# A change to a kernel

A Trainium2 kernel in raw Bass. Each change is traced through the code before it is run; then its result is given, and at the end why.

## The inputs

From the reference program:

~~~python
D_MODEL = 1024
BATCH = 1
SEQ = 256
DEPTH = 1
HEAD_DIM = 64
N_HEADS_MOBA = 8
N_HEADS_RWKV = 8
W_MOBA = N_HEADS_MOBA * HEAD_DIM
W_RWKV = N_HEADS_RWKV * HEAD_DIM
MOBA_BLOCK = 256
MOBA_TOPK = 3
Q_CHUNK = 32
NUM_BUCKETS = 32
MAX_DISTANCE = 1024
D_FF = 2816
DECAY_LORA = 64
AAA_LORA = 64
GATE_LORA = 160
RMS_EPS = 1e-6
GN_EPS = HEAD_DIM * 1e-5
IN_COLS = 3 * W_MOBA + 3 * W_RWKV + 2 * D_MODEL
kernel_name = "hybrid_moba_rwkv7_macaron"
_drawn_inputs = setup_inputs
def setup_inputs(seed: int = 0) -> dict:
    key = jax.random.key(seed)
    ks = iter(jax.random.split(key, 48))
    L, D = DEPTH, D_MODEL
    nrm = lambda shape, s: s * jax.random.normal(next(ks), shape, jnp.float32)
    uni = lambda shape, lo, hi: jax.random.uniform(next(ks), shape, jnp.float32, lo, hi)
    return {
        "x": jax.random.normal(next(ks), (BATCH, SEQ, D), jnp.float32),
        "rel_bias": nrm((NUM_BUCKETS, N_HEADS_MOBA), 0.1),
        "norm_ffn1": 1.0 + nrm((L, D), 0.05),
        "ffn1_gate": _dense(next(ks), (L, D, D_FF), D),
        "ffn1_up": _dense(next(ks), (L, D, D_FF), D),
        "ffn1_down": _dense(next(ks), (L, D_FF, D), D_FF),
        "norm_mix": 1.0 + nrm((L, D), 0.05),
        "w_in": _dense(next(ks), (L, D, IN_COLS), D),
        "mix_rkv": uni((L, 3, W_RWKV), 0.0, 1.0),
        "mix_wag": uni((L, 3, D), 0.0, 1.0),
        "w_lora_a": _dense(next(ks), (L, D, DECAY_LORA), D),
        "w_lora_b": _dense(next(ks), (L, DECAY_LORA, W_RWKV), DECAY_LORA, 0.1),
        "w0": uni((L, W_RWKV), -6.5, -1.5),
        "a_lora_a": _dense(next(ks), (L, D, AAA_LORA), D),
        "a_lora_b": _dense(next(ks), (L, AAA_LORA, W_RWKV), AAA_LORA, 0.1),
        "a0": nrm((L, W_RWKV), 0.1),
        "g_lora_a": _dense(next(ks), (L, D, GATE_LORA), D),
        "g_lora_b": _dense(next(ks), (L, GATE_LORA, W_RWKV), GATE_LORA),
        "k_k": 0.85 + nrm((L, W_RWKV), 0.05),
        "k_a": 1.0 + nrm((L, W_RWKV), 0.05),
        "r_k": nrm((L, N_HEADS_RWKV, HEAD_DIM), 0.1),
        "ln_x_w": 1.0 + nrm((L, W_RWKV), 0.05),
        "ln_x_b": nrm((L, W_RWKV), 0.02),
        "proj_a": _dense(next(ks), (L, W_MOBA, D), W_MOBA),
        "proj_b": _dense(next(ks), (L, W_RWKV, D), W_RWKV),
        "w_out": _dense(next(ks), (L, D, D), D),
        "norm_ffn2": 1.0 + nrm((L, D), 0.05),
        "ffn2_gate": _dense(next(ks), (L, D, D_FF), D),
        "ffn2_up": _dense(next(ks), (L, D, D_FF), D),
        "ffn2_down": _dense(next(ks), (L, D_FF, D), D_FF),
        "norm_final": 1.0 + nrm((D,), 0.05),
    }
def setup_inputs(seed=0):
    import zlib
    import numpy as np
    out = dict(_drawn_inputs(seed))
    spreads = {}
    factors = {'rel_bias': 6.669,
     'w_lora_a': 8.0,
     'w_lora_b': 8.0,
     'a_lora_a': 4.762,
     'a_lora_b': 4.783,
     'a0': 4.563,
     'k_k': 5.559,
     'k_a': 3.994,
     'ln_x_w': 4.118,
     'ln_x_b': 8.0,
     'norm_ffn2': 2.935}
    for name, (base, spread) in spreads.items():
        noise = np.random.default_rng([zlib.crc32(name.encode()), seed]).standard_normal(out[name].shape)
        drawn = base * np.exp(spread * noise) if base else spread * noise
        out[name] = __import__('jax').numpy.asarray(drawn.astype(out[name].dtype))
    for name, factor in factors.items():
        out[name] = (out[name] * factor).astype(out[name].dtype)
    return out
~~~

## The kernel

This version passes the check below. Parts that the changes do not touch are left out, as marked.

~~~python
from contextlib import ExitStack
import concourse.bass as bass
from concourse import mybir
import numpy as np
F32 = mybir.dt.float32
F32R = mybir.dt.float32r
ALU = mybir.AluOpType
ACT = mybir.ActivationFunctionType
P = 128
T = 256
D = 1024
KD = D // P
FF = 2816
FT = FF // P
W = 256
H = 8
HD = 64
WM = H * HD
HT = WM // P
C = 64
NCH = T // C
DL, AL, GL = 64, 64, 160
NB, MAXD = 32, 1024
# ... lines 24 to 30 stand in the diff
N_DOWN1 = N_FFN1 + 2 * FF // W
N_RKV = N_DOWN1 + NDOWN
# ... lines 33 to 35 left out
N_PROJ = N_GATE + 2 * D // W
N_OUT = N_PROJ + D // W
# ... lines 38 to 40 left out
VECS = {}
# ... lines 42 to 44 left out
    VECS[_name] = (sum(c for _, c in VECS.values()), _cols)
NVEC = sum(c for _, c in VECS.values())
# ... lines 47 to 51 left out
C_NEG = C_HOT + 384
C_ALL = C_NEG + 384
def shape_constants():
# ... lines 55 to 76 left out
    bucket = np.where(n < exact, n, np.minimum(large, NB - 1))
    c[:NB, C_HOT:C_HOT + 384] = np.arange(NB)[:, None] == bucket[None, :]
# ... lines 79 to 91 stand in the diff
ab_ready v_ready kc_ready
s_done logits negmax exp_done prob_ready pt_done pt_ready pv_done ya_hi ya_lo
# ... lines 94 to 101 left out
def trunk(nc, A, consts, out):
    bias_dram = nc.dram_tensor("bias_rows", (H, 384), F32, kind="Internal").ap()
    with ExitStack() as ctx:
        def sb(name, shape, dt=F32, scope=ctx):
            return scope.enter_context(nc.sbuf_tensor(name, shape, dt))
        sg = {n: ctx.enter_context(nc.semaphore(n)) for n in SIGNALS}
        w_landed = [ctx.enter_context(nc.semaphore(f"w_landed{i}")) for i in range(2)]
        bank = [ctx.enter_context(nc.psum_tensor(f"bank{i}", [P, 512], F32)) for i in range(8)]
        raw = [sb(f"w_raw{i}", [P, KD, W]) for i in range(2)]
        whi = [sb(f"w_hi{i}", [P, KD, W], F32R) for i in range(2)]
        wlo = [sb(f"w_lo{i}", [P, KD, W], F32R) for i in range(2)]
# ... lines 113 to 125 stand in the diff
            x_tok = sb("x_tok", [P, 2, D], scope=sc)
            vec_rows = sb("vec_rows", [NVEC, P], scope=sc)
            rel = sb("rel", [NB, H], scope=sc)
        with ExitStack() as sc:
            h_f = sb("h_f", [P, KD, T], scope=sc)
            hhi_f = sb("hhi_f", [P, KD, T], F32R, scope=sc)
            hlo_f = sb("hlo_f", [P, KD, T], F32R, scope=sc)
            silu = sb("silu", [P, 2, T], scope=sc)
            prod = sb("prod", [P, 2, T], scope=sc)
            hid_hi = sb("hid_hi_t", [P, FT, T], F32R, scope=sc)
            hid_lo = sb("hid_lo_t", [P, FT, T], F32R, scope=sc)
            out_tok = sb("out_tok", [P, 2, D], scope=sc)
        with ExitStack() as mix:
            def mb(name, shape, dt=F32, scope=mix):
                return sb(name, shape, dt, scope)
            r = mb("r", [P, HT, T])
            k = mb("k", [P, HT, T])
# ... lines 143 to 149 left out
            AR = mb("AR", [P, 2, HT, T])
            kt = mb("kt", [P, HT, T])
            gg = mb("gg", [P, HT, T])
            gates = mb("gates", [P, 2 * KD, T])
# ... lines 154 to 158 left out
            xa0, xa1 = gates[:, 0:KD], gates[:, KD:2 * KD]
            diff = AR[:, :, :, :].rearrange("p a j t -> p (a j) t")
# ... lines 161 to 163 left out
            with ExitStack() as sc:
                h_m = mb("h_m", [P, KD, T + 1], scope=sc)
                hhi_m = mb("hhi_m", [P, KD, T], F32R, scope=sc)
                hlo_m = mb("hlo_m", [P, KD, T], F32R, scope=sc)
                rkv = mb("rkv", [P, 3 * HT, T + 1], scope=sc)
# ... lines 169 to 175 left out
                flat = aa[:].rearrange("p j t -> p (j t)")
# ... lines 177 to 179 left out
                flat = gg[:].rearrange("p j t -> p (j t)")
                lgB0, lgB1 = flat[:, 0:WM], flat[0:GL - P, WM:2 * WM]
                qk = mb("qk", [P, 2 * HT, T], scope=sc)
                va = mb("va", [P, 2, WM], scope=sc)
# ... lines 184 to 189 left out
            with ExitStack() as sc:
# ... lines 191 to 193 left out
                NR = mb("NR", [P, H, 2, P], scope=sc)
                KK = mb("KK", [P, H, 2, P], scope=sc)
# ... lines 196 to 200 left out
                AX = mb("AX", [P, 2, H, P], scope=sc)
                AS = IU
            with ExitStack() as sc:
                ybhi = mb("ybhi", [P, HT, T], F32R, scope=sc)
                yblo = mb("yblo", [P, HT, T], F32R, scope=sc)
                pa = mb("pa", [P, 2, T], scope=sc)
# ... lines 207 to 212 stand in the diff
        up_w = [A["ffn1_up"][0].rearrange("(c p) f -> p c f", p=P),
# ... lines 214 to 224 left out
        def _(sp):
            def load(n, half, slot, src, kts=KD, first=0):
# ... lines 227 to 236 stand in the diff
                    load(2 * i + base + 1, None, 1, up_w[f][:, :, bass.ts(i, W)])
                with sp.Fori(0, D // W // 2) as jp:
                    for t in range(6):
                        k0 = sum(KS[:t % 3])
                        load(6 * jp + (down + t), None, t % 2,
                             down_w[f][:, k0:k0 + KS[t % 3], bass.ds(jp * (2 * W) + (t // 3) * W, W)], KS[t % 3])
                if f == 0:
# ... lines 244 to 254 left out
                    with sp.Fori(0, D // W // 2) as i:
                        for s in range(2):
                            cols = bass.ds(i * (2 * W) + s * W, W)
                            sp.wait_ge(sg["lo_ready"], 2 * i + N_PROJ + s - 1)
                            sp.dma_start(raw[s][:, 0:HT], proj_w[0][:, :, cols]).then_inc(w_landed[s], 16)
                            sp.dma_start(raw[s][:, HT:2 * HT], proj_w[1][:, :, cols]).then_inc(w_landed[s], 16)
# ... lines 261 to 285 stand in the diff
            for t, name in ((lwB, "w_lora_b"), (laB, "a_lora_b")):
                pool.dma_start(t, A[name][0]).then_inc(sg["lora_in"], 16)
            pool.dma_start(lgB0, A["g_lora_b"][0][0:P]).then_inc(sg["lora_in"], 16)
            pool.dma_start(lgB1, A["g_lora_b"][0][P:GL]).then_inc(sg["lora_in"], 16)
            nc.gpsimd.memset(one[:], 0.0).then_inc(sg["pads_zero"], 1)
            nc.gpsimd.memset(dec[:, :, 0:1], 0.0).then_inc(sg["pads_zero"], 1)
# ... lines 292 to 298 stand in the diff
                for c in range(KD):
                    nc.gpsimd.tensor_scalar(dst[:, c], diff[:, c], v("mix_wag", which * KD + c), None,
                                            ALU.mult).then_inc(signal, 1)
# ... lines 302 to 313 stand in the diff
                act.wait_ge(w_landed[slot], 16 * half)
                if not isinstance(n, int) or n >= 2:
                    act.wait_ge(sg["multiplied"], n - 1)
# ... lines 317 to 382 stand in the diff
            act.wait_ge(sg["ta_done"], 1)
            nc.scalar.activation(tas[:], bank[3][0:AL, 0:T], ACT.Copy).then_inc(sg["ta_ready"], 1)
# ... lines 385 to 393 left out
            nc.scalar.activation(dec[:, :, 1:C + 1], tmp[:].rearrange("p j (q c) -> p (j q) c", c=C), ACT.Exp,
# ... lines 395 to 406 stand in the diff
                    act.wait_ge(sg["decay_ready"], 1)
                    nc.scalar.activation(tmp[:], kkn[:], ACT.Square).then_inc(sg["kk_sq"], 1)
# ... lines 409 to 412 left out
                if c == 9:
                    act.wait_ge(sg["kk_ss"], 1)
                    for j in range(2):
                        nc.scalar.activation(tmp[:, 2 * j:2 * j + 2],
                                             bank[2 + j][:].rearrange("p (m t) -> p m t", m=2),
                                             ACT.Sqrt).then_inc(sg["kk_norm"], 1)
                if c == 10:
                    act.wait_ge(sg["g_done"], 1)
                    for j in range(2):
# ... lines 422 to 427 stand in the diff
                                     ACT.Copy).then_inc(sg["bias_ready"], 1)
# ... lines 429 to 445 left out
            for q in range(4):
                act.wait_ge(sg["vt_done"], 2 * q + 1)
                arr = (vt, None, bct, kct)[q]
                dst = AX[:, 0, :, 0:HD] if arr is None else arr[:, 0].rearrange("p (h n) -> p h n", n=HD)
# ... lines 450 to 479 left out
            nc.scalar.activation(ybhi[:], kt[:], ACT.Copy).then_inc(sg["yb_hi"], 1)
            for c in range(4):
                act.wait_ge(sg["merged"], c + 1)
# ... lines 483 to 498 stand in the diff
            def link(ins):
                chain[0] += 1
                ins.then_inc(sg["dve_chain"], 1)
                dve.wait_ge(sg["dve_chain"], chain[0])
            def lo(n, slot, kts=KD):
# ... lines 504 to 531 stand in the diff
                                            hid_hi[:, bass.ds(i * 2, 2)].bitcast(F32),
# ... lines 533 to 577 stand in the diff
                link(nc.vector.tensor_tensor(kt[:], src[:, :, 0:T], src[:, :, 1:T + 1], ALU.subtract))
                for j in range(HT):
                    last = nc.vector.scalar_tensor_tensor(out=dst[:, j], in0=kt[:, j], scalar=v("mix_rkv", which * HT + j),
                                                          in1=src[:, j, 1:T + 1], op0=ALU.mult, op1=ALU.add)
# ... lines 582 to 589 stand in the diff
                    shift_mix(1, k, 4)
# ... lines 591 to 682 left out
            for J in range(2):
# ... lines 684 to 722 left out
                for c in range(2):
                    src = bank[6 + c][:].rearrange("p (a j n) -> p a j n", a=2, j=HT)
# ... lines 725 to 753 left out
            dve.wait_ge(sg["g_ready"], 2)
# ... lines 755 to 760 stand in the diff
                link(nc.vector.tensor_tensor(pa[:], gates[:, 2 * c:2 * c + 2], bank2(b), ALU.mult))
                link(nc.vector.tensor_tensor(mg[:, 2 * c:2 * c + 2], gates[:, KD + 2 * c:KD + 2 * c + 2], bank2(b + 1),
                                             ALU.mult))
                nc.vector.tensor_tensor(mg[:, 2 * c:2 * c + 2], mg[:, 2 * c:2 * c + 2], pa[:],
                                        ALU.add).then_inc(sg["merged"], 1)
                dve.wait_ge(sg["m_hi"], c + 1)
                nc.vector.tensor_tensor(mlo[:, 2 * c:2 * c + 2], mg[:, 2 * c:2 * c + 2],
# ... lines 768 to 786 stand in the diff
            def part(dst, lhsT, rhs, start=False):
                return mm(dst, lhsT, rhs, start=start, stop=True, skip_group_check=True)
            def three(dst, slot, k_, cols, xh, xl, start, stop):
# ... lines 790 to 815 stand in the diff
                with pe.Fori(1, NG) as i:
                    chunk(i, 0)
                    chunk(i, 1)
                with pe.Fori(0, D // W // 2) as jp:
                    for t in range(6):
# ... lines 821 to 827 stand in the diff
                            for c in range(KS[part_]):
                                last = three(bank[2 + m][:, 0:T], s, c, slice(m * P, (m + 1) * P),
                                             hid_hi[:, k0 + c], hid_lo[:, k0 + c],
                                             k0 + c == 0, k0 + c == FT - 1)
# ... lines 832 to 840 stand in the diff
                                                   x_tok[:, j, (2 * q + c) * P:(2 * q + c + 1) * P], ident)
# ... lines 842 to 852 stand in the diff
                    pe.wait_ge(sg["mix_taken"], c - 1)
                columns(bank[s], s, hhi_m, hlo_m, q).then_inc(sg["multiplied"], 1)
# ... lines 855 to 862 left out
                return last
# ... lines 864 to 870 stand in the diff
                last = part(bank[6 + j // 2][:, (j % 2) * T:(j % 2 + 1) * T], lwB[:, j * P:(j + 1) * P], tws[:],
# ... lines 872 to 891 left out
            for j in range(HT):
                dst = bank[4 + j // 2][:, (j % 2) * T:(j % 2 + 1) * T]
# ... lines 894 to 1079 left out
            for c in range(4):
                pe.wait_ge(sg["lo_ready"], N_OUT + c + 1)
# ... lines 1082 to 1096 stand in the diff
        "ffn2_down", "norm_final")
def kernel(**inputs):
# ... lines 1099 to 1107 left out
    consts = nc.dram_tensor("in_consts", (P, C_ALL), F32, kind="ExternalInput").ap()
# ... lines 1109 to 1112 left out
~~~

## The check

Each version is built for the chip and then run in the instruction-level simulator with its race detector on. The run must end, and the outputs must be finite and agree with the reference within bounds. A version can fail by a data race, a semaphore race, a deadlock, NaN or inf, wrong values, a read of memory that it has not written, or a refusal by the build. The simulator fills memory that was never written with NaN and refuses most reads of bytes that still belong to an earlier tile.

## Change 1, to the kernel above

~~~diff
--- before.py
+++ after.py
@@ -24,7 +24,7 @@
 RMS_EPS = 1e-6
 GN_EPS = HD * 1e-5
 NEG = -1e30
-KS = (8, 8, 6)
+KS = (7, 7, 8)
 NDOWN = len(KS) * D // W
 EXP_HALF = float(np.exp(-0.5))
 N_FFN1 = 0
@@ -79,13 +79,13 @@
     c[:H, C_NEG:C_NEG + 384] = np.where(dist < 0, NEG, 0.0)[None, :]
     return c
 SIGNALS = """
-x_in vec_in const_in vecT x_T x_loaded vec_ready
+x_in0 x_in1 vec_in ident_in const_in vecT x_T x_loaded vec_ready
 hi_ready lo_ready multiplied
-squares mean_sq rms_ready rstd_ready h_ready hhi_ready hlo_ready
-silu_done hid_prod hid_hi hid_lo down_first x_ffn_even x_ffn_odd
+sq_one sq_sum mean_sq rms_ready rstd_ready gained hhi_ready hlo_ready h_ready
+gate_taken up_taken silu_done hid_prod hid_hi hid_lo down_first x_ffn_even x_ffn_odd
 bias_row bias_row_sb bias_out bias_in bias_flip bias_ready
 lora_in pads_zero h_diff xw_ready xa_ready xg_ready
-mix_taken
+mix_taken gate_sigmoid
 tw_done ta_done tg_done tw_ready ta_ready tg_ready
 z_done a_done g_done sig_w a_ready g_ready decay_ready scan_inputs
 dve_chain kk_sq_in kk_sq kk_ss kk_norm rkk_ready rkk_sum bonus_done
@@ -113,13 +113,15 @@
         x = sb("x", [P, KD, T])
         cst = sb("cst", [P, C_ALL])
         vec = sb("vec", [P, NVEC])
-        rms = sb("rms", [P, T])
-        rstd = sb("rstd", [P, T])
+        sq = sb("sq", [P, 2, T])
+        sqsum = sb("sqsum", [P, 2, T])
+        rstd = sb("rstd", [P, T + 2])
         bias_sb = sb("bias_sb", [H, 384])
         idle = sb("idle", [P, 2])
         def mat(name):
             return cst[:, CCOL[name]:CCOL[name] + P]
         ident, flip = mat("ident"), mat("flip")
+        rstd2 = rstd[:, 0:T].unsqueeze(1).to_broadcast([P, 2, T])
         def v(name, i):
             return vec[:, VECS[name][0] + i:VECS[name][0] + i + 1]
         with ExitStack() as sc:
@@ -207,6 +209,8 @@
                 mg = mb("mg", [P, KD, T], scope=sc)
                 mhi = mb("mhi", [P, KD, T], F32R, scope=sc)
                 mlo = mb("mlo", [P, KD, T], F32R, scope=sc)
+        h_m1 = h_m[:, :, 1:T + 1]
+        FINAL = ((0, 1), (5, 6))
         yy = r
         gate_w = [A["ffn1_gate"][0].rearrange("(c p) f -> p c f", p=P),
                   A["ffn2_gate"][0].rearrange("(c p) f -> p c f", p=P)]
@@ -227,10 +231,15 @@
                 if not isinstance(n, int) or n >= 2:
                     sp.wait_ge(sg["lo_ready"], n - 1)
                 sp.dma_start(raw[slot][:, first:first + kts], src).then_inc(w_landed[slot], 16)
-            sp.dma_start(x_tok[:], A["x"][0].rearrange("(j p) d -> p j d", p=P)).then_inc(sg["x_in"], 16)
-            sp.dma_start(cst[:], consts).then_inc(sg["const_in"], 16)
+            xs = A["x"][0].rearrange("(j p) d -> p j d", p=P)
+            sp.dma_start(cst[:, 0:P], consts[:, 0:P]).then_inc(sg["ident_in"], 16)
+            for half in range(2):
+                ds = slice(half * D // 2, (half + 1) * D // 2)
+                sp.dma_start(x_tok[:, :, ds], xs[:, :, ds]).then_inc(sg[f"x_in{half}"], 16)
             for f, base, down in FFN:
                 load(base, base // 2, 0, gate_w[f][:, :, 0:W])
+                if f == 0:
+                    sp.dma_start(cst[:, P:C_ALL], consts[:, P:C_ALL]).then_inc(sg["const_in"], 16)
                 load(base + 1, base // 2, 1, up_w[f][:, :, 0:W])
                 with sp.Fori(1, NG) as i:
                     load(2 * i + base, None, 0, gate_w[f][:, :, bass.ts(i, W)])
@@ -261,25 +270,36 @@
                     with sp.Fori(0, D // W // 2) as i:
                         for s in range(2):
                             load(2 * i + N_OUT + s, None, s, w_out[:, :, bass.ds(i * (2 * W) + s * W, W)])
-            sp.wait_ge(sg["final_copied"], 2)
-            sp.wait_ge(sg["final_copied_act"], 2)
-            sp.dma_start(out[0].rearrange("(j p) d -> p j d", p=P), out_tok[:]).then_inc(sg["out_stored"], 16)
-            sp.wait_ge(sg["out_stored"], 16)
+            os = out[0].rearrange("(j p) d -> p j d", p=P)
+            for g in range(2):
+                for j in range(2):
+                    sp.wait_ge((sg["final_copied"], sg["final_copied_act"])[j], g + 1)
+                    ds = slice(g * D // 2, (g + 1) * D // 2)
+                    sp.dma_start(os[:, j, ds], out_tok[:, j, ds]).then_inc(sg["out_stored"], 16)
+            sp.wait_ge(sg["out_stored"], 4 * 16)
         def landings(n):
             return n // 2 + 1 + max(0, min(n // 2, N_OUT // 2 - 1) - N_PROJ // 2 + 1)
         EXTRA2 = landings(N_FFN2) - (N_FFN2 // 2 + 1)
         @block.gpsimd
         def _(pool):
-            row = 0
-            for name, (at, cols) in VECS.items():
-                src = A[name]
-                flat = {1: "d -> d", 2: "l d -> (l d)", 3: "l a d -> (l a d)"}[len(src.shape)]
-                src = (src if len(src.shape) == 1 else src.rearrange(flat)).rearrange("(c p) -> c p", p=P)
-                pool.dma_start(vec_rows[at:at + cols, :], src).then_inc(sg["vec_in"], 16)
-            pool.dma_start(rel[:], A["rel_bias"]).then_inc(sg["vec_in"], 16)
+            def squares(q, signal, first, step):
+                for c in range(4):
+                    pool.wait_ge(signal, first + c * step)
+                    pair = x[:, 2 * c:2 * c + 2]
+                    if c == 0:
+                        if q:
+                            pool.wait_ge(sg["mean_sq"], q)
+                        nc.gpsimd.tensor_tensor(sqsum[:], pair, pair, ALU.mult).then_inc(sg["sq_sum"], 1)
+                    else:
+                        pool.wait_ge(sg["sq_sum"], 4 * q + c)
+                        nc.gpsimd.tensor_tensor(sq[:], pair, pair, ALU.mult).then_inc(sg["sq_one"], 1)
+                        pool.wait_ge(sg["sq_one"], 3 * q + c)
+                        nc.gpsimd.tensor_tensor(sqsum[:], sqsum[:], sq[:], ALU.add).then_inc(sg["sq_sum"], 1)
+            squares(0, sg["x_loaded"], 1, 1)
             pool.wait_ge(sg["bias_row_sb"], 1)
             pool.dma_start(bias_dram, bias_sb[:]).then_inc(sg["bias_out"], 16)
             pool.wait_ge(sg["bias_out"], 16)
+            squares(1, sg["x_ffn_odd"], 2, 1)
             pool.wait_ge(sg["x_ffn_odd"], 1 + KD // 2)
             for t, name in ((lwA, "w_lora_a"), (laA, "a_lora_a"), (lgA[:], "g_lora_a")):
                 pool.dma_start(t, A[name][0].rearrange("(c p) n -> p c n", p=P)).then_inc(sg["lora_in"], 16)
@@ -292,7 +312,7 @@
             nc.gpsimd.memset(rkv[:, :, 0:1], 0.0).then_inc(sg["pads_zero"], 1)
             pool.wait_ge(sg["pads_zero"], 3)
             nc.gpsimd.memset(one[:, :, 0:1], 1.0).then_inc(sg["pads_zero"], 1)
-            pool.wait_ge(sg["h_ready"], 2 * KD)
+            pool.wait_ge(sg["h_ready"], 1)
             nc.gpsimd.tensor_tensor(diff, h_m[:, :, 0:T], h_m[:, :, 1:T + 1], ALU.subtract).then_inc(sg["h_diff"], 1)
             pool.wait_ge(sg["h_diff"], 1)
             def mixed(which, dst, signal):
@@ -302,12 +322,13 @@
                 pool.wait_ge(signal, KD)
                 nc.gpsimd.tensor_tensor(dst, dst, h_m[:, :, 1:T + 1], ALU.add).then_inc(signal, 1)
             mixed(0, xa0, sg["xw_ready"])
-            mixed(1, xa1, sg["xa_ready"])
             pool.wait_ge(sg["tw_done"], 1)
             mixed(2, xa0, sg["xg_ready"])
             pool.wait_ge(sg["multiplied"], N_PROJ)
             pool.wait_ge(sg["xg_ready"], KD + 1)
             pool.dma_start(bias_w[:], bass.AP(bias_dram.tensor, 0, [[1, P], [384, H], [1, T]])).then_inc(sg["bias_in"], 16)
+            squares(2, sg["x_mix"], 1, 1)
+            squares(3, sg["x_ffn_odd"], 2 + KD // 2, 1)
         @block.scalar
         def _(act):
             def hi(n, half, slot, kts=KD):
@@ -317,66 +338,60 @@
                 nc.scalar.activation(whi[slot][:, 0:kts], raw[slot][:, 0:kts], ACT.Copy).then_inc(sg["hi_ready"], 1)
             def hi_at(n, kts=KD):
                 hi(n, landings(n), n % 2, kts)
-            def norm(q, h, hview, split=None):
-                for j in range(4):
-                    nc.scalar.activation(hview[:, 2 * j:2 * j + 2], x[:, 2 * j:2 * j + 2],
-                                         ACT.Square).then_inc(sg["squares"], 1)
+            def rms_root(q, cols=slice(0, T + 2)):
                 act.wait_ge(sg["mean_sq"], q + 1)
-                nc.scalar.activation(rms[:], bank[4][:, 0:T], ACT.Sqrt,
+                nc.scalar.activation(rstd[:, cols], bank[4][:, cols], ACT.Sqrt,
                                      bias=cst[:, C_EPS:C_EPS + 1]).then_inc(sg["rms_ready"], 1)
-                if split is not None:
-                    for j in range(4):
-                        act.wait_ge(sg["h_ready"], q * KD + 2 * j + 2)
-                        nc.scalar.activation(split[:, 2 * j:2 * j + 2], hview[:, 2 * j:2 * j + 2],
-                                             ACT.Copy).then_inc(sg["hhi_ready"], 1)
+            def h_hi(q, j, src, dst):
+                act.wait_ge(sg["gained"], q * KD + 2 * j + 2)
+                nc.scalar.activation(dst[:, 2 * j:2 * j + 2], src[:, 2 * j:2 * j + 2],
+                                     ACT.Copy).then_inc(sg["hhi_ready"], 1)
             def ffn(f, base, down):
                 extra = EXTRA2 if f else 0
                 g0 = NG * f
                 def body(i, nexts):
-                    act.wait_ge(sg["multiplied"], i * 2 + (base + 1))
-                    if not isinstance(i, int) or i + g0 > 0:
-                        act.wait_ge(sg["hid_prod"], i + g0)
-                    nc.scalar.activation(silu[:], bank[0][:], ACT.Silu).then_inc(sg["silu_done"], 1)
+                    act.wait_ge(sg["gate_taken"], i + (g0 + 1))
+                    nc.scalar.activation(silu[:], silu[:], ACT.Silu).then_inc(sg["silu_done"], 1)
                     nexts[0]()
                     nexts[1]()
                     act.wait_ge(sg["hid_prod"], i + (g0 + 1))
                     nc.scalar.activation(hid_hi[:, bass.ds(i * 2, 2)], prod[:], ACT.Copy).then_inc(sg["hid_hi"], 1)
                 def nexts(i):
                     return [lambda s=s: hi(2 * i + (base + 2 + s), i + (base // 2 + 2 + extra), s) for s in range(2)]
+                rms_root(2 * f)
                 body(0, nexts(0))
                 with act.Fori(1, NG - 1) as i:
                     body(i, nexts(i))
                 body(NG - 1, [lambda s=s: hi(down + s, down // 2 + 1 + extra, s) for s in range(2)])
-                def down_pair(jp, steps):
-                    for t in range(2, 2 + steps):
-                        hi(6 * jp + (down + t), 3 * jp + (down // 2 + t // 2 + 1 + extra), t % 2, KS[t % 3])
-                if f == 0:
-                    with act.Fori(0, 2) as jp:
-                        down_pair(jp, 6)
-                else:
-                    down_pair(0, 6)
-                    down_pair(1, 4)
-            act.wait_ge(sg["vecT"], 1)
-            nc.scalar.activation(vec[:], bank[7][:, 0:NVEC], ACT.Copy).then_inc(sg["vec_ready"], 1)
+                for s in range(NDOWN):
+                    if s == NDOWN - 1 and f == 0:
+                        h_hi(1, 3, h_m1, hhi_m)
+                    if s + 2 < NDOWN:
+                        hi(down + s + 2, (down + s + 2) // 2 + 1 + extra, s % 2, KS[(s + 2) % 3])
+                    elif f == 0:
+                        hi(down + s + 2, (down + s + 2) // 2 + 1, s % 2)
+                    if s % 3 == 2 and s < NDOWN - 1 and f == 0:
+                        h_hi(1, s // 3, h_m1, hhi_m)
+            for name, (at, cols) in VECS.items():
+                src = A[name]
+                flat = {1: "d -> d", 2: "l d -> (l d)", 3: "l a d -> (l a d)"}[len(src.shape)]
+                src = (src if len(src.shape) == 1 else src.rearrange(flat)).rearrange("(c p) -> c p", p=P)
+                act.dma_start(vec_rows[at:at + cols, :], src).then_inc(sg["vec_in"], 16)
+            act.dma_start(rel[:], A["rel_bias"]).then_inc(sg["vec_in"], 16)
             for q in range(4):
                 act.wait_ge(sg["x_T"], q + 1)
                 nc.scalar.activation(x[:, 2 * q:2 * q + 2], bank[q][:].rearrange("p (c t) -> p c t", c=2),
                                      ACT.Copy).then_inc(sg["x_loaded"], 1)
-            act.wait_ge(sg["x_loaded"], 4)
-            norm(0, h_f, h_f, hhi_f)
+            act.wait_ge(sg["vecT"], 1)
+            nc.scalar.activation(vec[:], bank[7][:, 0:NVEC], ACT.Copy).then_inc(sg["vec_ready"], 1)
             hi_at(0)
+            for j in range(4):
+                h_hi(0, j, h_f, hhi_f)
             hi_at(1)
             ffn(0, N_FFN1, N_DOWN1)
-            act.wait_ge(sg["x_ffn_odd"], 1 + KD // 2)
-            norm(1, h_m, h_m[:, :, 1:T + 1], hhi_m)
-            def take(c, slot, dst, func=ACT.Copy, scale=1.0):
-                act.wait_ge(sg["multiplied"], N_RKV + c + 1)
-                nc.scalar.activation(dst, bank[slot][:].rearrange("p (m t) -> p m t", m=2), func,
-                                     scale=scale).then_inc(sg["mix_taken"], 1)
             n = N_RKV
-            act.wait_ge(sg["pads_zero"], 4)
+            rms_root(1)
             for c in range(6):
-                take(c, c % 2, rkv[:, 2 * c:2 * c + 2, 1:T + 1])
                 hi_at(n + c + 2)
             act.wait_ge(sg["tw_done"], 1)
             nc.scalar.activation(tws[:], bank[2][0:DL, 0:T], ACT.Tanh).then_inc(sg["tw_ready"], 1)
@@ -395,12 +410,6 @@
                                  scale=-EXP_HALF).then_inc(sg["decay_ready"], 1)
             for c in range(6, 20):
                 n = N_RKV + c
-                if c < 10:
-                    take(c, c % 2, qk[:, 2 * (c - 6):2 * (c - 6) + 2], scale=HD ** -0.5 if c < 8 else 1.0)
-                elif c < 12:
-                    take(c, c % 2, va[:, :, (c - 10) * W:(c - 9) * W])
-                else:
-                    take(c, c % 2, gates[:, 2 * (c - 12):2 * (c - 12) + 2], ACT.Sigmoid)
                 hi_at(n + 2)
                 if c == 7:
                     act.wait_ge(sg["kk_sq_in"], 1)
@@ -422,6 +431,10 @@
                         nc.scalar.activation(gg[:, 2 * j:2 * j + 2],
                                              bank[4 + j][:].rearrange("p (m t) -> p m t", m=2),
                                              ACT.Copy).then_inc(sg["g_ready"], 1)
+                if c >= 12:
+                    act.wait_ge(sg["mix_taken"], c + 1)
+                    gate = gates[:, 2 * (c - 12):2 * (c - 12) + 2]
+                    nc.scalar.activation(gate, gate, ACT.Sigmoid).then_inc(sg["gate_sigmoid"], 1)
             act.wait_ge(sg["bias_flip"], 1)
             for q in range(4):
                 nc.scalar.activation(bias[:, 2 * q:2 * q + 2], bank[2 + q][:].rearrange("p (h t) -> p h t", h=2),
@@ -483,16 +496,18 @@
                 nc.scalar.activation(mhi[:, 2 * c:2 * c + 2], mg[:, 2 * c:2 * c + 2], ACT.Copy).then_inc(sg["m_hi"], 1)
                 hi_at(N_PROJ + c + 2)
             for c in range(4):
+                if c == 3:
+                    h_hi(2, c, h_f, hhi_f)
                 hi_at(N_OUT + c + 2)
-            act.wait_ge(sg["x_mix"], 4)
-            norm(2, h_f, h_f, hhi_f)
+                if c < 3:
+                    h_hi(2, c, h_f, hhi_f)
             ffn(1, N_FFN2, N_DOWN2)
-            act.wait_ge(sg["x_ffn_odd"], 1 + KD)
-            norm(3, h_f, h_f)
-            for q in (1, 3):
-                act.wait_ge(sg["final_T"], q + 1)
-                nc.scalar.activation(out_tok[:, q // 2, (q % 2) * 512:(q % 2 + 1) * 512], bank[q][:],
-                                     ACT.Copy).then_inc(sg["final_copied_act"], 1)
+            rms_root(3, slice(T, T + 2))
+            act.wait_ge(sg["rstd_ready"], 4)
+            act.wait_ge(sg["final_T"], 2)
+            for g in range(2):
+                nc.scalar.activation(out_tok[:, 1, g * 512:(g + 1) * 512], bank[FINAL[g][1]][:], ACT.Identity,
+                                     scale=rstd[:, T + 1:T + 2]).then_inc(sg["final_copied_act"], 1)
         @block.vector
         def _(dve):
             chain = [0]
@@ -504,28 +519,36 @@
                 dve.wait_ge(sg["hi_ready"], n + 1)
                 nc.vector.tensor_tensor(wlo[slot][:, 0:kts], raw[slot][:, 0:kts],
                                         whi[slot][:, 0:kts].bitcast(F32), ALU.subtract).then_inc(sg["lo_ready"], 1)
-            def norm(q, gain, hview, split=None):
+            GAINS = ("norm_ffn1", "norm_mix", "norm_ffn2", "norm_final")
+            def gain(q, j, dst):
+                for m in range(2):
+                    nc.vector.tensor_scalar(dst[:, 2 * j + m], x[:, 2 * j + m], v(GAINS[q], 2 * j + m), None,
+                                            ALU.mult).then_inc(sg["gained"], 1)
+            def h_lo(q, j, src, hh, hl):
+                dve.wait_ge(sg["hhi_ready"], 4 * q + j + 1)
+                nc.vector.tensor_tensor(hl[:, 2 * j:2 * j + 2], src[:, 2 * j:2 * j + 2],
+                                        hh[:, 2 * j:2 * j + 2].bitcast(F32), ALU.subtract).then_inc(sg["hlo_ready"], 1)
+            def inverse_rms(q, cols=slice(0, T + 2)):
                 dve.wait_ge(sg["rms_ready"], q + 1)
-                link(nc.vector.reciprocal(rstd[:], rms[:]))
-                for c in range(KD):
-                    nc.vector.scalar_tensor_tensor(out=hview[:, c], in0=x[:, c], scalar=v(gain, c), in1=rstd[:],
-                                                   op0=ALU.mult, op1=ALU.mult).then_inc(sg["h_ready"], 1)
-                if split is not None:
-                    for j in range(4):
-                        dve.wait_ge(sg["hhi_ready"], 4 * q + j + 1)
-                        nc.vector.tensor_tensor(split[1][:, 2 * j:2 * j + 2], hview[:, 2 * j:2 * j + 2],
-                                                split[0][:, 2 * j:2 * j + 2].bitcast(F32),
-                                                ALU.subtract).then_inc(sg["hlo_ready"], 1)
+                nc.vector.reciprocal(rstd[:, cols], rstd[:, cols]).then_inc(sg["rstd_ready"], 1)
+                dve.wait_ge(sg["rstd_ready"], q + 1)
             def ffn(f, base, down):
                 g0 = NG * f
                 def body(i, nexts):
+                    dve.wait_ge(sg["multiplied"], i * 2 + (base + 1))
+                    if not isinstance(i, int) or i + g0 > 0:
+                        dve.wait_ge(sg["hid_prod"], i + g0)
+                    nc.vector.tensor_tensor(silu[:], bank[0][:].rearrange("p (m t) -> p m t", m=2), rstd2,
+                                            ALU.mult).then_inc(sg["gate_taken"], 1)
                     nexts[0]()
                     dve.wait_ge(sg["multiplied"], i * 2 + (base + 2))
-                    dve.wait_ge(sg["silu_done"], i + (g0 + 1))
                     if not isinstance(i, int) or i + g0 > 0:
                         dve.wait_ge(sg["hid_lo"], i + g0)
-                    nc.vector.tensor_tensor(prod[:], silu[:], bank[1][:].rearrange("p (m t) -> p m t", m=2),
-                                            ALU.mult).then_inc(sg["hid_prod"], 1)
+                    nc.vector.tensor_tensor(prod[:], bank[1][:].rearrange("p (m t) -> p m t", m=2), rstd2,
+                                            ALU.mult).then_inc(sg["up_taken"], 1)
+                    dve.wait_ge(sg["up_taken"], i + (g0 + 1))
+                    dve.wait_ge(sg["silu_done"], i + (g0 + 1))
+                    nc.vector.tensor_tensor(prod[:], silu[:], prod[:], ALU.mult).then_inc(sg["hid_prod"], 1)
                     nexts[1]()
                     dve.wait_ge(sg["hid_hi"], i + (g0 + 1))
                     nc.vector.tensor_tensor(hid_lo[:, bass.ds(i * 2, 2)], prod[:],
@@ -533,45 +556,66 @@
                                             ALU.subtract).then_inc(sg["hid_lo"], 1)
                 def nexts(i):
                     return [lambda s=s: lo(2 * i + (base + 2 + s), s) for s in range(2)]
+                inverse_rms(2 * f)
                 body(0, nexts(0))
                 with dve.Fori(1, NG - 1) as i:
                     body(i, nexts(i))
                 body(NG - 1, [lambda s=s: lo(down + s, s) for s in range(2)])
-                def add_down(jp, half, m):
-                    if m == 0:
-                        dve.wait_ge(sg["down_first"], 2 * jp + (half + f * (D // W) + 1))
-                    else:
-                        dve.wait_ge(sg["multiplied"], 6 * jp + (down + 3 * half + 3))
-                    xt = x[:, bass.ds(4 * jp + (2 * half + m), 1)].rearrange("p a t -> p (a t)")
-                    nc.vector.scalar_tensor_tensor(out=xt, in0=bank[2 + m][:, 0:T], scalar=0.5, in1=xt,
-                                                   op0=ALU.mult, op1=ALU.add)\
-                        .then_inc((sg["x_ffn_even"], sg["x_ffn_odd"])[m], 1)
-                def down_pair(jp, steps):
-                    for t in range(6):
-                        if t < steps:
-                            lo(6 * jp + (down + t + 2), t % 2, KS[(t + 2) % 3])
-                        if t % 3 == 1:
-                            add_down(jp, t // 3, 0)
-                            add_down(jp, t // 3, 1)
-                if f == 0:
-                    with dve.Fori(0, 2) as jp:
-                        down_pair(jp, 6)
-                else:
-                    down_pair(0, 6)
-                    down_pair(1, 4)
+                q, hv = 2 * f + 1, (h_m1, h_f)[f]
+                for s in range(NDOWN):
+                    j = s // 3
+                    if s == NDOWN - 1 and f == 0:
+                        h_lo(q, j, hv, hhi_m, hlo_m)
+                    if s + 2 < NDOWN or f == 0:
+                        lo(down + s + 2, s % 2, KS[(s + 2) % 3] if s + 2 < NDOWN else KD)
+                    if s % 3 == 1:
+                        for m in range(2):
+                            if m == 0:
+                                dve.wait_ge(sg["down_first"], j + f * (D // W) + 1)
+                            else:
+                                dve.wait_ge(sg["multiplied"], down + 3 * j + 3)
+                            nc.vector.scalar_tensor_tensor(out=x[:, 2 * j + m], in0=bank[2 + m][:, 0:T], scalar=0.5,
+                                                           in1=x[:, 2 * j + m], op0=ALU.mult, op1=ALU.add)\
+                                .then_inc((sg["x_ffn_even"], sg["x_ffn_odd"])[m], 1)
+                        for signal in ("x_ffn_even", "x_ffn_odd"):
+                            dve.wait_ge(sg[signal], j + f * (D // W) + 2)
+                        gain(q, j, hv)
+                    if s % 3 == 2 and s < NDOWN - 1 and f == 0:
+                        h_lo(q, j, hv, hhi_m, hlo_m)
             nc.vector.memset(idle[:, 0:1], 0.0).then_inc(sg["x_ffn_even"], 1)
             nc.vector.memset(idle[:, 1:2], 0.0).then_inc(sg["x_ffn_odd"], 1)
+            dve.wait_ge(sg["vec_ready"], 1)
+            for j in range(4):
+                dve.wait_ge(sg["x_loaded"], j + 1)
+                gain(0, j, h_f)
+            lo(0, 0)
+            for j in range(4):
+                h_lo(0, j, h_f, hhi_f, hlo_f)
             dve.wait_ge(sg["bias_row"], 1)
             nc.vector.tensor_tensor(bias_sb[:], bank[6][0:H, 0:384], cst[0:H, C_NEG:C_NEG + 384],
                                     ALU.add).then_inc(sg["bias_row_sb"], 1)
-            dve.wait_ge(sg["vec_ready"], 1)
-            norm(0, "norm_ffn1", h_f, (hhi_f, hlo_f))
-            lo(0, 0)
             lo(1, 1)
             ffn(0, N_FFN1, N_DOWN1)
-            dve.wait_ge(sg["x_ffn_odd"], 1 + KD // 2)
             link(nc.vector.memset(h_m[:, :, 0:1], 0.0))
-            norm(1, "norm_mix", h_m[:, :, 1:T + 1], (hhi_m, hlo_m))
+            inverse_rms(1)
+            dve.wait_ge(sg["hlo_ready"], 8)
+            nc.vector.tensor_tensor(h_m1, h_m1, rstd[:, 0:T].unsqueeze(1).to_broadcast([P, KD, T]),
+                                    ALU.mult).then_inc(sg["h_ready"], 1)
+            def take(c):
+                dve.wait_ge(sg["multiplied"], N_RKV + c + 1)
+                src = bank[c % 2][:].rearrange("p (m t) -> p m t", m=2)
+                if c in (10, 11):
+                    for j in range(2):
+                        last = nc.vector.tensor_scalar(va[:, j, (c - 10) * W:(c - 9) * W], src[:, j],
+                                                       rstd[:, T + j:T + j + 1], None, ALU.mult)
+                elif c in (6, 7):
+                    last = nc.vector.scalar_tensor_tensor(out=qk[:, 2 * (c - 6):2 * (c - 6) + 2], in0=src,
+                                                          scalar=HD ** -0.5, in1=rstd2, op0=ALU.mult, op1=ALU.mult)
+                else:
+                    dst = (rkv[:, 2 * c:2 * c + 2, 1:T + 1] if c < 6 else qk[:, 2 * (c - 6):2 * (c - 6) + 2] if c < 10
+                           else gates[:, 2 * (c - 12):2 * (c - 12) + 2])
+                    last = nc.vector.tensor_tensor(dst, src, rstd2, ALU.mult)
+                last.then_inc(sg["mix_taken"], 1)
             def shift_mix(which, dst, chunk):
                 dve.wait_ge(sg["mix_taken"], chunk)
                 src = rkv[:, which * HT:(which + 1) * HT]
@@ -582,8 +626,16 @@
                 link(last)
             view = lambda t: t[:].rearrange("p j (q c) -> p (j q) c", c=C)
             bank2 = lambda i: bank[i][:].rearrange("p (m t) -> p m t", m=2)
+            dve.wait_ge(sg["pads_zero"], 4)
             for c in range(20):
+                take(c)
                 lo(N_RKV + c + 2, c % 2)
+                if c == 2:
+                    dve.wait_ge(sg["h_diff"], 1)
+                    for i in range(KD):
+                        nc.vector.scalar_tensor_tensor(out=xa1[:, i], in0=diff[:, i], scalar=v("mix_wag", KD + i),
+                                                       in1=h_m1[:, i], op0=ALU.mult,
+                                                       op1=ALU.add).then_inc(sg["xa_ready"], 1)
                 if c == 1:
                     shift_mix(0, r, 2)
                 if c == 3:
@@ -755,6 +807,7 @@
             nc.vector.tensor_tensor(kt[:], yy[:], gg[:], ALU.mult).then_inc(sg["yb_ready"], 1)
             dve.wait_ge(sg["yb_hi"], 1)
             nc.vector.tensor_tensor(yblo[:], kt[:], ybhi[:].bitcast(F32), ALU.subtract).then_inc(sg["yb_lo"], 1)
+            dve.wait_ge(sg["gate_sigmoid"], 8)
             for c in range(4):
                 dve.wait_ge(sg["multiplied"], N_PROJ + c + 1)
                 b = 2 * (c % 2)
@@ -768,19 +821,22 @@
                                         mhi[:, 2 * c:2 * c + 2].bitcast(F32), ALU.subtract).then_inc(sg["m_lo"], 1)
                 lo(N_PROJ + c + 2, c % 2)
             for c in range(4):
-                lo(N_OUT + c + 2, c % 2)
                 dve.wait_ge(sg["multiplied"], N_OUT + c + 1)
                 nc.vector.tensor_tensor(x[:, 2 * c:2 * c + 2], x[:, 2 * c:2 * c + 2], bank2(4 + c % 2),
                                         ALU.add).then_inc(sg["x_mix"], 1)
-            dve.wait_ge(sg["x_mix"], 4)
-            norm(2, "norm_ffn2", h_f, (hhi_f, hlo_f))
+                dve.wait_ge(sg["x_mix"], c + 1)
+                gain(2, c, h_f)
+                if c == 3:
+                    h_lo(2, c, h_f, hhi_f, hlo_f)
+                lo(N_OUT + c + 2, c % 2)
+                if c < 3:
+                    h_lo(2, c, h_f, hhi_f, hlo_f)
             ffn(1, N_FFN2, N_DOWN2)
-            dve.wait_ge(sg["x_ffn_odd"], 1 + KD)
-            norm(3, "norm_final", h_f)
-            for q in (0, 2):
-                dve.wait_ge(sg["final_T"], q + 1)
-                nc.vector.tensor_copy(out_tok[:, q // 2, (q % 2) * 512:(q % 2 + 1) * 512], bank[q][:])\
-                    .then_inc(sg["final_copied"], 1)
+            inverse_rms(3, slice(T, T + 2))
+            dve.wait_ge(sg["final_T"], 2)
+            for g in range(2):
+                nc.vector.tensor_scalar(out_tok[:, 0, g * 512:(g + 1) * 512], bank[FINAL[g][0]][:],
+                                        rstd[:, T:T + 1], None, ALU.mult).then_inc(sg["final_copied"], 1)
         @block.tensor
         def _(pe):
             mm = nc.tensor.matmul
@@ -790,26 +846,32 @@
                 mm(dst, whi[slot][:, k_, cols], xl, start=start, stop=False)
                 mm(dst, wlo[slot][:, k_, cols], xh, start=False, stop=False)
                 return mm(dst, whi[slot][:, k_, cols], xh, start=False, stop=stop)
+            def mean_square(q, cols=True):
+                pe.wait_ge(sg["sq_sum"], 4 * q + 4)
+                if cols:
+                    for a in range(2):
+                        part(bank[4][:, 0:T], mat("mean_d"), sqsum[:, a], a == 0)
+                for j in range(2):
+                    for a in range(2):
+                        last = part(bank[4][:, T + j:T + j + 1], sqsum[:, a, j * P:(j + 1) * P],
+                                    mat("mean_d")[:, 0:1], not cols and a + j == 0)
+                last.then_inc(sg["mean_sq"], 1)
             def columns(dst, slot, hh, hl, q=None, ks=range(KD)):
                 for m in range(2):
+                    if q is not None and m == 1:
+                        mean_square(q)
                     for c in ks:
                         if q is not None and m == 0 and c % 2 == 0:
                             pe.wait_ge(sg["hlo_ready"], 4 * q + c // 2 + 1)
                         last = three(dst[:, m * T:(m + 1) * T], slot, c, slice(m * P, (m + 1) * P),
                                      hh[:, c], hl[:, c], c == ks[0], c == ks[-1])
                 return last
-            def norm(q, hview):
-                for c in range(KD):
-                    if c % 2 == 0:
-                        pe.wait_ge(sg["squares"], 4 * q + c // 2 + 1)
-                    last = mm(bank[4][:, 0:T], mat("mean_d"), hview[:, c], start=c == 0, stop=c == KD - 1)
-                last.then_inc(sg["mean_sq"], 1)
             def ffn(f, base, down, q):
                 g0 = NG * f
                 def chunk(i, s, q_=None):
                     pe.wait_ge(sg["lo_ready"], 2 * i + (base + 1 + s))
                     if not isinstance(i, int) or i + g0 > 0:
-                        pe.wait_ge((sg["silu_done"], sg["hid_prod"])[s], i + g0)
+                        pe.wait_ge((sg["gate_taken"], sg["up_taken"])[s], i + g0)
                     columns(bank[s], s, hhi_f, hlo_f, q_).then_inc(sg["multiplied"], 1)
                 chunk(0, 0, q)
                 chunk(0, 1)
@@ -821,7 +883,7 @@
                         part_, s, half = t % 3, t % 2, t // 3
                         k0 = sum(KS[:part_])
                         pe.wait_ge(sg["lo_ready"], 6 * jp + (down + t + 1))
-                        pe.wait_ge(sg["hid_lo"], g0 + (k0 + KS[part_]) // 2)
+                        pe.wait_ge(sg["hid_lo"], g0 + (k0 + KS[part_] + 1) // 2)
                         for m in range(2):
                             if part_ == 0:
                                 pe.wait_ge((sg["x_ffn_even"], sg["x_ffn_odd"])[m], 2 * jp + (f * (D // W) + half + 1))
@@ -832,9 +894,9 @@
                             if part_ == 2 and m == 0:
                                 last.then_inc(sg["down_first"], 1)
                         last.then_inc(sg["multiplied"], 1)
-            pe.wait_ge(sg["const_in"], 16)
-            pe.wait_ge(sg["x_in"], 16)
+            pe.wait_ge(sg["ident_in"], 16)
             for q in range(4):
+                pe.wait_ge(sg[f"x_in{q // 2}"], 16)
                 for c in range(2):
                     for j in range(2):
                         last = nc.tensor.transpose(bank[q][:, c * T + j * P:c * T + (j + 1) * P],
@@ -842,11 +904,11 @@
                 last.then_inc(sg["x_T"], 1)
             pe.wait_ge(sg["vec_in"], 16 * (len(VECS) + 1))
             nc.tensor.transpose(bank[7][:, 0:NVEC], vec_rows[:], ident[0:NVEC, 0:NVEC]).then_inc(sg["vecT"], 1)
+            pe.wait_ge(sg["const_in"], 16)
             mm(bank[6][0:H, 0:384], rel[:], cst[0:NB, C_HOT:C_HOT + 384], start=True, stop=True)\
                 .then_inc(sg["bias_row"], 1)
-            norm(0, h_f)
+            pe.wait_ge(sg["x_loaded"], 4)
             ffn(0, N_FFN1, N_DOWN1, 0)
-            norm(1, h_m[:, :, 1:T + 1])
             def product(c, s, q=None):
                 pe.wait_ge(sg["lo_ready"], N_RKV + c + 1)
                 if not isinstance(c, int) or c >= 2:
@@ -864,7 +926,7 @@
             pe.wait_ge(sg["lora_in"], 16 * 7)
             pe.wait_ge(sg["xw_ready"], KD + 1)
             lora_in(bank[2][0:DL, 0:T], lwA, xa0, slice(0, DL)).then_inc(sg["tw_done"], 1)
-            pe.wait_ge(sg["xa_ready"], KD + 1)
+            pe.wait_ge(sg["xa_ready"], KD)
             lora_in(bank[3][0:AL, 0:T], laA, xa1, slice(0, AL)).then_inc(sg["ta_done"], 1)
             pe.wait_ge(sg["tw_ready"], 1)
             for j in range(HT):
@@ -1082,15 +1144,16 @@
                 if c >= 2:
                     pe.wait_ge(sg["x_mix"], c - 1)
                 columns(bank[4 + c % 2], c % 2, mhi, mlo).then_inc(sg["multiplied"], 1)
-            norm(2, h_f)
             ffn(1, N_FFN2, N_DOWN2, 2)
-            norm(3, h_f)
-            pe.wait_ge(sg["h_ready"], 4 * KD)
-            for q in range(4):
+            for g in range(2):
                 for i in range(4):
-                    last = nc.tensor.transpose(bank[q][:, i * P:(i + 1) * P],
-                                               h_f[:, 4 * (q % 2) + i, (q // 2) * P:(q // 2 + 1) * P], ident)
+                    c = 4 * g + i
+                    pe.wait_ge(sg["gained"], 3 * KD + c // 2 * 2 + 2)
+                    for j in range(2):
+                        last = nc.tensor.transpose(bank[FINAL[g][j]][:, i * P:(i + 1) * P],
+                                                   h_f[:, c, j * P:(j + 1) * P], ident)
                 last.then_inc(sg["final_T"], 1)
+            mean_square(3, False)
 _INS = ("x", "rel_bias", "norm_ffn1", "ffn1_gate", "ffn1_up", "ffn1_down", "norm_mix", "w_in", "mix_rkv",
         "mix_wag", "w_lora_a", "w_lora_b", "w0", "a_lora_a", "a_lora_b", "a0", "g_lora_a", "g_lora_b", "k_k",
         "k_a", "r_k", "ln_x_w", "ln_x_b", "proj_a", "proj_b", "w_out", "norm_ffn2", "ffn2_gate", "ffn2_up",
~~~

### Trace

1. Hunks in order.
 - KS becomes (7, 7, 8).
 - Signals: x_in0/1, ident_in, sq_one, sq_sum, gained, gate_taken, up_taken and gate_sigmoid are added; x_in and squares are dropped.
 - Buffers: rms is replaced by sq, sqsum and an rstd of [P, T+2].
 - SP: loads are split, and most of `cst` now follows the first gate load.
 - Pool: the squares sums move here; the vector-row DMAs move to ACT; mixed(1) leaves.
 - ACT: norm becomes rms_root and h_hi; the takes leave; the down loop is unrolled.
 - DVE: gain, h_lo, inverse_rms and take are added; the `bias_row` wait moves later.
 - PE: mean_square on bank 4 sits inside columns; final transposes go to banks 0, 1, 5, 6.

2. KS. Sums stay 22, NDOWN stays 12, and no part exceeds the 8 slots of `raw`. PE waits `(k0 + KS[part_] + 1) // 2`: 4, 7, 11 groups of two tiles, against needed tiles 0..6, 0..13, 0..21. Four groups give 8 tiles, seven give 14, eleven give 22. Correct.

3. Pool squares. At c=0 sqsum is overwritten after `mean_sq >= q`, so PE has read the previous sums. At c=1..3, `sq` is written after sq_sum 4q+c, and added after sq_one 3q+c. For q=3: c=1 waits 13 and 10, c=3 waits 15 and 12. sq_sum ends at 16, which `mean_square(3, False)` awaits. Data waits: x_ffn_odd gets 1 from the memset, then 4 per FFN; q=1 waits 2..5 and q=3 waits 6..9, one per pair. The even add precedes the odd one on DVE, a strict FIFO. Balanced.

4. Does mean_square mix groups in bank 4? With cols=True the a=0 matmul on columns 0:256 starts, clearing the bits of the whole bank. The Trainium skill's page "PSUM — Partial Sum Buffer" states that the next write without the start flag to clear columns overwrites. Column 256 then overwrites at a=0 and adds at a=1; column 257 likewise. With cols=False the start comes at a+j==0. Bank 0 is a different bank, so it is untouched. Shapes: lhsT [128,128], rhs [128,1], out [128,1]. Legal.

5. rstd. rms_root writes it, and the reciprocal runs in place after rms_ready q+1. Are old readers done at rms_root(1)? ACT has passed hid_prod NG, which follows the FFN reads. At rms_root(2) ACT has passed mix_taken 20. At rms_root(3) only columns 256 and 257 change, whose readers were the va takes and the reciprocal of inverse_rms(2), both done before the second FFN's gate_taken. Closed.

6. FFN body. DVE writes silu after hid_prod i, when the product that read it is done; ACT applies Silu in place after gate_taken i+1; prod is rewritten after hid_lo i, and hid_hi's read precedes that. PE reuses banks after gate_taken and up_taken. Closed.

7. Down loop, f=0. DVE at s=1 adds, waits both x signals at j+2, and gains pair 0; ACT at s=2 runs h_hi(1,0) on gained 10; DVE's h_lo(1,0) follows on hhi_ready 5. At s=10 gain 3 happens, and at s=11 both engines do the split before the next weight tile. No cycle. h_m may lie over FFN bytes still being read, but the mix allocations of the left-out lines decide that offset; not judged.

8. Prologue and shared bytes. `x_tok`, `vec_rows` and `rel` live in an ExitStack that closes before `h_f`, `hhi_f` and the rest are allocated, so the later tiles take the freed bytes. x_tok is 2·1024·4 = 8192 bytes per partition, then vec_rows 512, then rel 32. h_f is 8·256·4 = 8192, then hhi_f begins. So h_f lies on x_tok, while vec_rows and rel lie at the start of hhi_f: rel at bytes 512..543 of hhi_f, inside `hhi_f[:, 0]`, columns 128..135, partitions 0..31.
 - Is x_tok read after h_f is written? `gain(0, j, h_f)` follows `vec_ready`, which follows vecT, which PE issues after all four x transposes; MATMULs complete in program order on TensorE. Closed.
 - Is vec_rows read after hhi_f is written? vecT precedes vec_ready, gained and then h_hi. Closed.

9. Is rel read after hhi_f is written? The reader is `mm(bank[6][0:H, 0:384], rel[:], ...)`, now behind `pe.wait_ge(sg["const_in"], 16)`, and it comes after the vecT transpose on PE. The writer is ACT's `h_hi(0, 0, h_f, hhi_f)`, covering hhi_f[:, 0:2], which contains rel's bytes. ACT's path to it: x_T 1..4, vecT 1, w_landed[0] >= 16 through hi_at(0), then gained >= 2. DVE's gained rests on vec_ready and x_loaded 1. None of these implies bias_row 1 or const_in.

10. Does another line close it? Before the change DVE waited `bias_row`, added the mask, and only then ran norm(0), whose h_ready released ACT's split; that chain ordered rel's read before hhi_f's write. The new DVE order is gain, lo(0,0), h_lo four times, and only then `dve.wait_ge(sg["bias_row"], 1)`. ACT has no bias_row or const_in wait before h_hi. Its first dependence on PE after const_in is mean_sq, in ffn, later. The gate load's landing does not help: it is issued before the const DMA, and the DMA page of the Trainium skill states that completion is not FIFO per issuing engine; const even comes later in issue order. The write and the read therefore have no ordering edge in either direction. The timing is close too: a 1 MiB gate load and its copy on ACT on one side, the const landing on the other.

11. Remaining places. Final stores wait on final_copied and final_copied_act one group at a time, and the last wait is 4·16 = 64. xa1 is written by DVE on h_diff, and PE waits KD = 8, matching eight increments. ACT's gate sigmoids give 8 for `gate_sigmoid`. Each closes.

12. Weighing. The arithmetic, counts and bank flags hold. The fault is step 9: the bias_row matmul's read of rel against ACT's first hhi_f write over the same bytes, with the ordering wait moved after it. It is structural on every schedule and met in the prologue. A race detector is expected to name it before any value is compared; a refused read of reused bytes is the lesser alternative.

Verdict before the run: it fails with a data race (chance of passing: 12 in 100).

### Result

The version failed with a data race.

~~~text
RaceCondition: Single-core race (core 0)
WRITE(hhi_f) without proper synchronization with prior op READ(rel) which is PE instruction #18, but this WRITE is only synchronized with PE instructions through #17.
Prior Instruction I-1877 :  PE Matmult wait:S[const_in]>=16 out=[dt.float32@bank6_set:[[512, 8], [1, 384]]] in=[dt.float32@cst_set+1730:[[2498, 32], [1, 384]], dt.float32@rel_set:[[8, 32], [1, 8]]] start_tensor_calc=True stop_tensor_calc=True tile_size=(32, 32) tile_position=(0, 0)  update:S[bias_row]++1
Current Instruction I-501 : ACT Activation wait:S[gained]>=2 out=[dt.float32r@hhi_f_set:[[2048, 128], [1, 512]]] in=[dt.float32@h_f_set:[[2048, 128], [1, 512]], 0, 1, 0] func=ActivationFunctionType.Copy  update:S[hhi_ready]++1
~~~

## Trying a fix

Step 9 found it: PE instruction #18 is the `bias_row` matmul reading `rel`, and `WRITE(hhi_f)` is ACT's `h_hi(0, 0, h_f, hhi_f)`, ordered only through #17, the vecT transpose. ACT must itself wait for `bias_row`; DVE's early gains can then stay.

~~~diff
--- before.py
+++ after.py
@@ -386,4 +386,5 @@
             nc.scalar.activation(vec[:], bank[7][:, 0:NVEC], ACT.Copy).then_inc(sg["vec_ready"], 1)
             hi_at(0)
+            act.wait_ge(sg["bias_row"], 1)
             for j in range(4):
                 h_hi(0, j, h_f, hhi_f)
~~~

The count of one is reached when the matmul completes, so every `hhi_f` write follows the read of `rel`. No cycle arises: that matmul needs `vecT` and `const_in`, and SP issues the constant load after the first gate load without waiting for ACT's split. No count or space changes. The main risk is a hidden second fault, likely `h_m` written during the first down loop over bytes whose placement rests on left-out lines. Chance of passing: 77 in 100.

The patched version passed the check.

The run confirms that the added wait on `bias_row` closes the race; the patched version was not run on a chip. It cures the fault and gives up one overlap: ACT's first split can no longer precede the landing of `const_in`. "ACT must itself wait" is too strong: restoring DVE's `bias_row` wait ahead of its first gains, or giving `rel` bytes of its own, would also do. The `h_m` risk was a guess at left-out lines.

## Why change 1 failed

The deciding rule, that two accesses to the same bytes from two engines, at least one of them a write, need a chain of semaphores between them, is in the message and in the Trainium skill's architecture page, which calls unsynced concurrent access a real hazard. Before the change, DVE's `bias_row` wait ahead of `norm(0, ...)` protected these lines. A chip could be harmed too: if the activation lands first, the matmul reads split activations as `rel`. No chip run shows it.

The trace in hindsight. The forecast before the first run was right: a data race, on the pair it named. Steps 8 to 10 decided it, and they hold. Step 7 left the `h_m` offset, which rests on left-out allocations, unjudged; the patched version's pass settles it for the simulator, as it does the counts of steps 2, 3 and 11. Step 10's closeness in time was a guess; no run measures it. No second fault showed.

To carry over. When a change moves a wait, delays an access to a tile of a closed allocation scope, or brings forward a write to a later tile, compute which later tile takes the old bytes and check that the waits before its first write to them still imply that every old access has finished.
